# A change to a kernel

A Trainium2 kernel in Tile for eight cores. Each change is traced through the code before it is run; then its result is given, and at the end why.

## The inputs

From the reference program:

~~~python
D_MODEL = 1024
BATCH = 1
SEQ = 2048
DEPTH = 1
CHUNK = 64
N_META = 16
D_CONV = D_MODEL // 2
N_SB_HEADS = 8
SB_HEAD_DIM = 64
D_SB = N_SB_HEADS * SB_HEAD_DIM
D_MIX = D_CONV + D_SB
CONV_WIDTH = 31
Q_BLOCK = 128
D_IN_PROJ = 3 * D_CONV + 4 * D_SB
RMS_EPS = 1e-6
LN_EPS = 1e-5
kernel_name = "hymba_conformer_stickbreaking_trunk"
_drawn_inputs = setup_float32
def setup_float32(seed: int = 0) -> dict:
    key = jax.random.key(0)
    ks = jax.random.split(key, 12)
    f32 = jnp.float32
    nrm = lambda k, shape, s: jax.random.normal(k, shape, f32) * s
    return {
        "x": nrm(ks[0], (BATCH, SEQ, D_MODEL), 1.0),
        "meta_tokens": nrm(ks[1], (N_META, D_MODEL), 1.0),
        "pre_norm_g": 1.0 + nrm(ks[2], (DEPTH, D_MODEL), 0.02),
        "post_norm_g": 1.0 + nrm(ks[3], (DEPTH, D_MODEL), 0.02),
        "w_in": nrm(ks[4], (DEPTH, D_MODEL, D_IN_PROJ), D_MODEL ** -0.5),
        "conv_w": nrm(ks[5], (DEPTH, CONV_WIDTH, D_CONV), CONV_WIDTH ** -0.5),
        "conv_b": nrm(ks[6], (DEPTH, D_CONV), 0.02),
        "conv_ln_g": 1.0 + nrm(ks[7], (DEPTH, D_CONV), 0.02),
        "conv_ln_b": nrm(ks[8], (DEPTH, D_CONV), 0.02),
        "w_pw2": nrm(ks[9], (DEPTH, D_CONV, D_CONV), D_CONV ** -0.5),
        "b_pw2": nrm(ks[10], (DEPTH, D_CONV), 0.02),
        "w_out": nrm(ks[11], (DEPTH, D_MIX, D_MODEL), D_MIX ** -0.5),
    }
def setup_float32(seed=0):
    import zlib
    import numpy as np
    out = dict(_drawn_inputs(seed))
    spreads = {}
    factors = {'post_norm_g': 4.248,
     'conv_b': 3.023,
     'conv_ln_g': 4.783,
     'conv_ln_b': 5.923,
     'b_pw2': 3.341}
    for name, (base, spread) in spreads.items():
        noise = np.random.default_rng([zlib.crc32(name.encode()), seed]).standard_normal(out[name].shape)
        drawn = base * np.exp(spread * noise) if base else spread * noise
        out[name] = __import__('jax').numpy.asarray(drawn.astype(out[name].dtype))
    for name, factor in factors.items():
        out[name] = (out[name] * factor).astype(out[name].dtype)
    return out
def setup_inputs():
    return {k: jnp.asarray(v).astype(jnp.bfloat16) for k, v in setup_float32(0).items()}
~~~

## The kernel

This version passes the check below. Lines that stand in the diff are not repeated here, as marked.

~~~python
import ml_dtypes
import numpy as np
import concourse.bass as bass
from concourse import mybir
DT = mybir.dt
ALU = mybir.AluOpType
AF = mybir.ActivationFunctionType
BF = DT.bfloat16
F32 = DT.float32
GROUPS = [list(range(8))]
NB = 16
A_BLKS = 8
B_BLKS = 7
KPAD = 128
def input_shard_spec():
    return {}
def _bf(a):
    return np.asarray(a, dtype=np.float32).astype(ml_dtypes.bfloat16)
def _consts():
    ident = np.eye(128, dtype=np.float32)
    q = np.arange(128)[:, None]
    k = np.arange(128)[None, :]
    neg = np.where(k < q, 0.0, -30000.0).astype(np.float32)
    m32 = (np.arange(128)[:, None] % 32 == np.arange(32)[None, :]).astype(np.float32)
    ones = np.full((128, 128), 1.0 / 512.0, np.float32)
    cst = np.concatenate([ident, neg, m32, ones], axis=1)
    sel = np.zeros((8, 76, 76), np.float32)
    for r in range(8):
        sel[r] = np.eye(76)
        if r == 0:
            sel[r, 0:30, 0:30] = 0
            for j in range(16):
                sel[r, 60 + j, 14 + j] = 1.0
    return _bf(cst), _bf(sel.reshape(8 * 76, 76))
def kernel(tc, ins, outs):
    nc = tc.nc
    out = outs[0]
    out2 = out[0]
    x = ins["x"][0]
    w_in = ins["w_in"][0]
    cst_np, sel_np = _consts()
    cst_d = nc.inline_tensor(cst_np, name="cst_tab")
    sel_d = nc.inline_tensor(sel_np, name="sel_tab")
    pid = nc.sync.partition_id()
    pidp = nc.gpsimd.partition_id()
    from contextlib import ExitStack
    es = ExitStack()
# ... lines 48 to 56 stand in the diff
    def after(d, first):
        tc.add_manual_dep(d.ins, first.ins.name, mybir.DependencyInfo(mybir.DependencyClass.Sync, mybir.DependencyReason.DATA), reason="dma order")
    warm = t1([1, 8], F32, "warm")
    nc.vector.memset(warm[:], 0.0)
    nc.scalar.activation(out=warm[:], in_=warm[:], func=AF.Sigmoid)
    xo = t1([128, 2, 1024], BF, "xo")
    hm = t1([76, 1024], BF, "hm", "T3")
    xv = x.rearrange("(b r p) d -> p r b d", b=2, r=8, p=128)
    nc.sync.dma_start(out=xo[:, 0, :], in_=xv[:, bass.ds(pid, 1), 0, :].rearrange("p r d -> p (r d)"))
    nc.sync.dma_start(out=xo[:, 1, :], in_=xv[:, bass.ds(pid, 1), 1, :].rearrange("p r d -> p (r d)"))
    nc.sync.dma_start(out=hm[0:30, :], in_=x[bass.ds((pid * 128 + 2018) % 2048, 30), :])
    nc.sync.dma_start(out=hm[30:60, :], in_=x[bass.ds(pid * 128 + 994, 30), :])
    cst = t1([128, 416], BF, "cst")
    nc.scalar.dma_start(out=cst[:], in_=cst_d[:, :])
    ident = cst[:, 0:128]
    negm = cst[:, 128:256]
    m32 = cst[:, 256:288]
    ones = cst[:, 288:416]
    vrow = t1([24, 128], BF, "vrow")
    nc.scalar.dma_start(out=vrow[0:8, :], in_=ins["pre_norm_g"][0].rearrange("(a p) -> a p", p=128))
    nc.scalar.dma_start(out=hm[60:76, :], in_=ins["meta_tokens"][:, :])
    sel = t1([76, 76], BF, "sel")
    nc.sync.dma_start(out=sel[:], in_=sel_d[bass.ds(pid * 76, 76), :])
    for j, nm in enumerate(("conv_b", "conv_ln_g", "conv_ln_b", "b_pw2")):
        nc.gpsimd.dma_start(out=vrow[8 + 4 * j:12 + 4 * j, :], in_=ins[nm][0].rearrange("(a p) -> a p", p=128))
    wnat = t1([31, 512], BF, "wnat")
    nc.gpsimd.dma_start(out=wnat[:], in_=ins["conv_w"][0])
    wglu = t1([128, 8, 1536], BF, "wglu", "G")
    wv_ = w_in.rearrange("(k p) n -> p k n", p=128)
    wqkvg = t1([128, 8, 256], BF, "wqkvg")
    for j in range(4):
        nc.sync.dma_start(out=wqkvg[:, :, 64 * j:64 * j + 64], in_=wv_[:, :, bass.ds(pid * 64 + 1536 + 512 * j, 64)])
    nc.sync.dma_start(out=wglu[:, :, 512:1024], in_=wv_[:, :, 512:1024])
    wpw2 = t1([128, 4, 512], BF, "wpw2")
    pgb = t1([128, 1024], BF, "pgb")
    xr = t1([128, 2, 1024], BF, "xr")
    def late_loads(first):
        after(nc.sync.dma_start(out=wglu[:, :, 1024:1536], in_=wv_[:, :, 1024:1536]), first)
        after(nc.sync.dma_start(out=wpw2[:], in_=ins["w_pw2"][0].rearrange("(k p) n -> p k n", p=128)), first)
        after(nc.sync.dma_start(out=pgb[:], in_=ins["post_norm_g"][0:1, :].to_broadcast([128, 1024])), first)
        for b in range(B_BLKS):
# ... lines 98 to 108 stand in the diff
    rs = t1([128, 3], F32, "rs")
# ... lines 110 to 127 stand in the diff
        for b in range(2):
            pt = PT.tile([128, 8, 128], BF, name="pt", tag="pt")
            for k in range(8):
                nc.tensor.transpose(pt[:, k, :], un[:, b, 128 * k:128 * k + 128], ident)
            lo, hi = (0, 8) if b == 0 else (0, 4)
            nc.vector.tensor_tensor(out=uT[:, b, lo:hi, :], in0=pt[:, lo:hi, :], in1=g8[:, lo:hi].unsqueeze(2).to_broadcast([128, hi - lo, 128]), op=ALU.mult)
            for k in range(hi, 8):
                uT_done = nc.scalar.activation(out=uT[:, b, k, :], in_=pt[:, k, :], func=AF.Copy, scale=g8[:, k:k + 1])
            inc = cc.remote_dma_broadcast_einops(uall[b][:], uT[:, b, :, :].rearrange("p k t -> p (k t)"), remote_sem=cc.sems[b], repeat="R p f -> S p R f")
        for b in range(2):
# ... lines 138 to 159 stand in the diff
            nc.tensor.matmul(pg[:, :, 30:158], w, uT[:, :, k, :], start=False, stop=(k == 7), skip_group_check=True)
        return pg
    def glu_b():
        for cb in range(4):
            pg = glu_mm(512, cb)
            nc.scalar.activation(out=sgb[:, cb, :, :], in_=pg[:], func=AF.Sigmoid)
    def glu_a():
        for cb in range(4):
            pg = glu_mm(0, cb)
            last = nc.vector.tensor_tensor(out=xs[:, cb, :, 0:158], in0=pg[:], in1=sgb[:, cb, :, :], op=ALU.mult)
            yield
# ... lines 171 to 186 stand in the diff
    for r in range(4):
        nc.vector.tensor_copy(wsel[32 * r:32 * r + 32, :, :], wps[32 * r:32 * r + 32, :, :].rearrange("p g (d f) -> p g d f", f=4)[:, :, :, r])
# ... lines 189 to 216 stand in the diff
            if i == 1:
                yield
        nc.scalar.copy(vv[:, 1 + 4 * j:5 + 4 * j, :], pv[:, :, 0:64])
        sg = W2.tile([128, 4, 64], F32, name="sg")
        nc.scalar.activation(out=sg[:], in_=pv[:, :, 64:128], func=AF.Sigmoid)
        nc.vector.tensor_tensor(out=gs[:, 4 * j:4 * j + 4, :], in0=pv[:, :, 64:128], in1=sg[:], op=ALU.mult)
        yield
    NA = 3
# ... lines 225 to 235 stand in the diff
    so_done = {}
    rA = t1([128, 4, 128], BF, "rA")
    rB = t1([128, 4, B_BLKS * 16], BF, "rB")
    rC = t1([128, 4, 128], BF, "rC")
    def chunks(i):
        n = i + 1
        res = []
        while n > 0:
            if n > 4:
                c = 4
            elif n == 4:
                c = 2
            else:
                c = n
# ... lines 250 to 310 stand in the diff
            inc = cc.remote_dma_broadcast_einops(dst, src, remote_sem=recv, rearrange=rearrange, repeat=repeat, sizes=sizes)
            cc.wait_inc(recv, inc, acquire=[dst])
    cT = t1([128, 2, 4, 128], BF, "cT")
    call = t1([128, 8, 512], BF, "call", "WD")
# ... lines 315 to 321 stand in the diff
                                     X[:, g, 320 * cb:320 * cb + 320].rearrange("p (s t) -> p s t", s=2)[:, :, 4 * d:4 * d + 128], start=(d == 0), stop=(d == 7),
                                     tile_position=(0, 32 * g), skip_group_check=True)
# ... lines 324 to 336 stand in the diff
            nc.vector.scalar_tensor_tensor(out=vj[:], in0=mu2[:, 1, 128 * sg_:128 * sg_ + 128], scalar=0.0, in1=ident, op0=ALU.max, op1=ALU.mult, accum_out=vd[:, sg_:sg_ + 1])
# ... lines 338 to 356 stand in the diff
            nc.scalar.activation(out=sl[:, cb, :], in_=yn2[:, cb, :], func=AF.Sigmoid, scale=lng[:, cb:cb + 1], bias=lnb[:, cb:cb + 1])
            nc.vector.tensor_scalar(out=lin[:, cb, :], in0=yn2[:, cb, :], scalar1=lng[:, cb:cb + 1], scalar2=lnb[:, cb:cb + 1], op0=ALU.mult, op1=ALU.add)
        cs = t1([128, 4, 256], BF, "cs")
# ... lines 360 to 366 stand in the diff
            yield
        exch(call[:], cT[:, 1, :, :].rearrange("p c t -> p (c t)"), "c", repeat="R p f -> S p R f")
        yield
# ... lines 370 to 376 stand in the diff
            nc.scalar.activation(out=sg[:], in_=pg[:], func=AF.Sigmoid)
            nc.vector.tensor_tensor(out=gate[:, cb, :, :], in0=pg[:], in1=sg[:], op=ALU.mult)
            yield
        nc.sync.dma_start(out=woc, in_=ins["w_out"][0, 0:512, :].rearrange("(k p) n -> p k n", p=128))
        wosv = ins["w_out"][0, 512:1024, :].rearrange("(h q l) n -> h l q n", h=8, q=4, l=16)
# ... lines 382 to 412 stand in the diff
    yBall_ = t1([128, B_BLKS, 1024], BF, "yBall_", "uall1")
    yAall = yAall_[:]
# ... lines 415 to 460 stand in the diff
~~~

## The check

Each version is built for the chip and then run in the instruction-level simulator with its race detector on. The run must end, and the outputs must be finite and agree with the reference within bounds. A version can fail by a data race, a semaphore race, a deadlock, NaN or inf, wrong values, a read of memory that it has not written, or a refusal by the build. The simulator fills memory that was never written with NaN and refuses most reads of bytes that still belong to an earlier tile. Tile gives a tile its slot at its first write; tiles of one tag take their slots in the order in which the code first writes them, while other ready work may be reordered; a deadlock over slots is found when the kernel is built. The race detector takes semaphore waits and drains, with what follows from them, as order. Queue order serves between TensorE's matmuls and transposes, except in the row-tile case below; on another engine it does not order a compute instruction's write after an earlier compute instruction's read, whatever the distance. It also counts as data races, when nothing orders them, two engines on one PSUM bank and 32-partition quadrant, reads included; two matmuls from different row tiles of one tiling mode into one bank and quadrant; and two Pool instructions in which different Q7 cores both read or both write the same 16 partitions, the cores being counted from each operand's start partition. A wait on an engine's compute instruction covers its earlier compute instructions. Most reads of SBUF or PSUM bytes last written under another tensor's name are refused, padding included.

## Change 1, to the kernel above

~~~diff
--- before.py
+++ after.py
@@ -48,9 +48,11 @@
     P1 = es.enter_context(tc.tile_pool(name="const", bufs=1))
     W3 = es.enter_context(tc.tile_pool(name="work", bufs=3))
     W2 = es.enter_context(tc.tile_pool(name="work2", bufs=2))
-    PZ = es.enter_context(tc.tile_pool(name="pz", bufs=4, space=bass.MemoryType.PSUM))
+    PZ = es.enter_context(tc.tile_pool(name="pz", bufs=2, space=bass.MemoryType.PSUM))
     PT = es.enter_context(tc.tile_pool(name="pt", bufs=2, space=bass.MemoryType.PSUM))
     PO = es.enter_context(tc.tile_pool(name="po", bufs=2, space=bass.MemoryType.PSUM))
+    ET = mybir.EngineType
+    es.enter_context(tc.manual_schedule(engines={ET.PE, ET.Activation, ET.DVE}))
     es.enter_context(nc.allow_non_contiguous_dma(reason="small strided loads"))
     def t1(shape, dt, name, tag=None):
         return P1.tile(shape, dt, name=name, tag=tag or name)
@@ -98,11 +100,11 @@
             after(nc.sync.dma_start(out=xr[16 * b:16 * b + 16, 0, :], in_=x[bass.ds(pid * 16 + 128 * (A_BLKS + b), 16), :]), first)
         after(nc.sync.dma_start(out=xr[:, 1, :], in_=x[128 * 15:2048, :]), first)
     vec = t1([128, 24], F32, "vec")
-    g8 = vec[:, 0:8]
+    g8 = t1([128, 8], F32, "g8")
     convb, lng, lnb, bpw = (vec[:, 8 + 4 * j:12 + 4 * j] for j in range(4))
-    vps = PZ.tile([128, 8], BF, name="vps", tag="z")
+    vps = PZ.tile([128, 8], BF, name="vps", tag="m")
     nc.tensor.transpose(vps[:, :], vrow[0:8, :], ident[0:8, 0:8])
-    nc.scalar.copy(g8, vps[:])
+    nc.scalar.activation(out=g8[:], in_=vps[:], func=AF.Copy, scale=32.0)
     mhalf = t1([128, 4], F32, "mhalf")
     nc.gpsimd.memset(mhalf[:], -0.5)
     ss = t1([128, 3], F32, "ss")
@@ -110,18 +112,20 @@
     un = t1([128, 2, 1024], BF, "un", "T1")
     junkh = t1([128, 1024], BF, "junkh", "T5")
     def rstd(c, m):
-        nc.vector.tensor_scalar(out=rs[0:m, c:c + 1], in0=ss[0:m, c:c + 1], scalar1=1.0 / 1024, scalar2=1e-6, op0=ALU.mult, op1=ALU.add)
-        nc.gpsimd.tensor_tensor(out=rs[0:m, c:c + 1], in0=rs[0:m, c:c + 1], in1=mhalf[0:m, 0:1], op=ALU.pow)
+        nc.vector.tensor_scalar(out=rs[0:m, c:c + 1], in0=ss[0:m, c:c + 1], scalar1=1024e-6, scalar2=None, op0=ALU.add)
+        return nc.gpsimd.tensor_tensor(out=rs[0:m, c:c + 1], in0=rs[0:m, c:c + 1], in1=mhalf[0:m, 0:1], op=ALU.pow)
+    uh = t1([76, 1024], BF, "uh", "T4")
     nc.scalar.activation(out=un[:, 0, :], in_=xo[:, 0, :], func=AF.Square, accum_out=ss[:, 0:1])
     rstd(0, 128)
     nc.vector.scalar_tensor_tensor(out=un[:, 1, :], in0=xo[:, 1, :], scalar=1.0, in1=xo[:, 1, :], op0=ALU.mult, op1=ALU.mult, accum_out=ss[:, 1:2])
     rstd(1, 128)
     nc.scalar.activation(out=junkh[0:76, :], in_=hm[:], func=AF.Square, accum_out=ss[0:76, 2:3])
-    rstd(2, 76)
-    for b in range(2):
-        nc.vector.tensor_scalar(out=un[:, b, :], in0=xo[:, b, :], scalar1=rs[:, b:b + 1], scalar2=None, op0=ALU.mult)
-    uh = t1([76, 1024], BF, "uh", "T4")
+    nc.vector.tensor_scalar(out=un[:, 0, :], in0=xo[:, 0, :], scalar1=rs[:, 0:1], scalar2=None, op0=ALU.mult)
+    rs_done = rstd(2, 76)
+    nc.vector.tensor_scalar(out=un[:, 1, :], in0=xo[:, 1, :], scalar1=rs[:, 1:2], scalar2=None, op0=ALU.mult)
     nc.vector.tensor_scalar(out=uh[:], in0=hm[:], scalar1=rs[0:76, 2:3], scalar2=None, op0=ALU.mult)
+    def late_pool(inst):
+        after(inst, rs_done)
     uT = t1([128, 2, 8, 128], BF, "uT")
     uall = [t1([128, 8, 1024], BF, f"uall{b}") for b in range(2)]
     with tc.collective(replica_groups=GROUPS, shared_outs=[uall[0][:], uall[1][:]], sems=2, stream="u") as cc:
@@ -138,22 +142,22 @@
             cc.wait_inc(cc.sems[b], inc, acquire=[uall[b][:]])
     after(nc.sync.dma_start(out=wglu[:, :, 0:512], in_=wv_[:, :, 0:512]), uT_done)
     uav = [uall[b][:].rearrange("p r (k t) -> p r k t", k=8) for b in range(2)]
-    ph = PZ.tile([128, 8, 60], F32, name="ph", tag="z")
-    pm = PZ.tile([128, 8, 16], F32, name="pm", tag="z")
+    ph = PZ.tile([128, 8, 60], F32, name="ph", tag="m")
+    pm = PZ.tile([128, 8, 16], F32, name="pm", tag="m")
     for k in range(8):
         nc.tensor.matmul(ph[:, k, :], uh[:, 128 * k:128 * k + 128], sel[:, 0:60], start=True, stop=True)
         nc.tensor.matmul(pm[:, k, :], uh[:, 128 * k:128 * k + 128], sel[:, 60:76], start=True, stop=True)
     uhT = t1([128, 8, 60], BF, "uhT")
-    nc.vector.tensor_tensor(out=uhT[:], in0=ph[:], in1=g8.unsqueeze(2).to_broadcast([128, 8, 60]), op=ALU.mult)
+    nc.vector.tensor_tensor(out=uhT[:], in0=ph[:], in1=g8[:].unsqueeze(2).to_broadcast([128, 8, 60]), op=ALU.mult)
     umT = t1([128, 8, 128], BF, "umT")
-    nc.gpsimd.memset(umT[:], 0.0)
-    nc.vector.tensor_tensor(out=umT[:, :, 112:128], in0=pm[:], in1=g8.unsqueeze(2).to_broadcast([128, 8, 16]), op=ALU.mult)
+    late_pool(nc.gpsimd.memset(umT[:], 0.0))
+    nc.vector.tensor_tensor(out=umT[:, :, 112:128], in0=pm[:], in1=g8[:].unsqueeze(2).to_broadcast([128, 8, 16]), op=ALU.mult)
     xs = t1([128, 4, 2, 160], BF, "xs")
-    nc.gpsimd.memset(xs[:, :, :, 158:160], 0.0)
+    late_pool(nc.gpsimd.memset(xs[:, :, :, 158:160], 0.0))
     sgb = t1([128, 4, 2, 158], BF, "sgb")
     X = t1([128, 4, 1280], BF, "X", "X")
     def glu_mm(half, cb):
-        pg = PZ.tile([128, 2, 158], F32, name="pg", tag="z")
+        pg = PZ.tile([128, 2, 158], F32, name="pg", tag="m")
         for k in range(8):
             w = wglu[:, k, half + 128 * cb: half + 128 * cb + 128]
             nc.tensor.matmul(pg[:, :, 0:30], w, uhT[:, k, :].rearrange("p (s t) -> p s t", s=2), start=(k == 0), stop=(k == 7), skip_group_check=True)
@@ -171,16 +175,14 @@
         xf = xs[:].rearrange("p c s t -> p (c s t)")
         for r in range(4):
             for g in range(4):
-                nc.sync.dma_start(out=X[32 * r:32 * r + 32, g, 0:1276], in_=xf[32 * g:32 * g + 32, r:r + 1276])
+                q = nc.sync if r < 2 else nc.scalar
+                q.dma_start(out=X[32 * r:32 * r + 32, g, 0:1276], in_=xf[32 * g:32 * g + 32, r:r + 1276])
         late_loads(last)
         yield
     glu_b()
-    vps2 = PZ.tile([128, 24], BF, name="vps2", tag="z")
-    nc.tensor.transpose(vps2[:, :], vrow[:], ident[0:24, 0:24])
-    nc.scalar.copy(vec[:, 8:24], vps2[:, 8:24])
     wrep = t1([31, 16, 4, 32], BF, "wrep", "T2")
-    nc.gpsimd.tensor_copy(wrep[:], wnat[:].rearrange("p (g c) -> p g c", c=32).unsqueeze(2).to_broadcast([31, 16, 4, 32]))
-    wps = PZ.tile([128, 16, 32], F32, name="wps", tag="z")
+    late_pool(nc.gpsimd.tensor_copy(wrep[:], wnat[:].rearrange("p (g c) -> p g c", c=32).unsqueeze(2).to_broadcast([31, 16, 4, 32])))
+    wps = PZ.tile([128, 16, 32], F32, name="wps", tag="m")
     for g in range(16):
         nc.tensor.matmul(wps[:, g, :], wrep[:, g, :, :].rearrange("p f c -> p (f c)"), ident[0:31, 0:32], start=True, stop=True)
     wsel = t1([128, 16, 8], BF, "wsel")
@@ -189,28 +191,33 @@
     WD = t1([128, 128, 32], BF, "WD", "WD")
     nc.gpsimd.tensor_tensor(out=WD[:], in0=wsel[:].rearrange("p g d -> p (g d)").unsqueeze(2).to_broadcast([128, 128, 32]),
                             in1=m32.unsqueeze(1).to_broadcast([128, 128, 32]), op=ALU.mult)
+    vps2 = PZ.tile([128, 24], BF, name="vps2", tag="m")
+    nc.tensor.transpose(vps2[:, :], vrow[:], ident[0:24, 0:24])
+    nc.scalar.copy(vec[:, 8:24], vps2[:, 8:24])
     qk = t1([128, 2048], BF, "qk")
     kT = t1([128, KPAD + 2048], BF, "kT")
     after(nc.gpsimd.memset(kT[64:128, :], 0.0), uT_done)
     vv = t1([128, 17, 64], BF, "vv")
     gs = t1([128, 16, 64], BF, "gs")
-    pkm = PZ.tile([128, 16], F32, name="pkm", tag="z")
+    pkm = PZ.tile([128, 16], F32, name="pkm", tag="m")
     for k in range(8):
         nc.tensor.matmul(pkm[0:64, :], wqkvg[:, k, 64:128], umT[:, k, 112:128], start=(k == 0), stop=(k == 7))
     nc.vector.tensor_copy(kT[0:64, 112:128], pkm[0:64, :])
-    pvm = PZ.tile([128, 64], F32, name="pvm", tag="z")
+    pvm = PZ.tile([128, 64], F32, name="pvm", tag="m")
     for k in range(8):
         nc.tensor.matmul(pvm[:], umT[:, k, :], wqkvg[:, k, 128:192], start=(k == 0), stop=(k == 7))
     nc.vector.tensor_copy(vv[:, 0, :], pvm[:])
     def proj(j):
         b, r0 = j // 2, 4 * (j % 2)
-        pq = PZ.tile([128, 512], F32, name="pq", tag="z")
+        pq = PZ.tile([128, 512], F32, name="pq", tag="m")
         for k in range(8):
             nc.tensor.matmul(pq[:], wqkvg[:, k, 0:128], uav[b][:, r0:r0 + 4, k, :], start=(k == 0), stop=(k == 7))
+            if k == 3:
+                yield
         nc.vector.tensor_copy(kT[0:64, KPAD + 512 * j:KPAD + 512 * j + 512], pq[64:128, :])
         nc.scalar.copy(qk[:, 512 * j:512 * j + 512], pq[:])
         yield
-        pv = PZ.tile([128, 4, 128], F32, name="pv", tag="z")
+        pv = PZ.tile([128, 4, 128], F32, name="pv", tag="m")
         for i in range(4):
             for k in range(8):
                 nc.tensor.matmul(pv[:, i, :], uav[b][:, r0 + i, k, :], wqkvg[:, k, 128:256], start=(k == 0), stop=(k == 7))
@@ -225,11 +232,11 @@
     abufs = []
     for i in range(NA):
         ab = t1([128, KPAD + 2048], BF, f"ab{i}")
-        nc.gpsimd.memset(ab[:, 0:112], 0.0)
+        late_pool(nc.gpsimd.memset(ab[:, 0:112], 0.0))
         abufs.append(ab)
     PB = [t1([128, 2072], F32, f"PB{i}") for i in range(2)]
     for pb_ in PB:
-        nc.gpsimd.memset(pb_[:, 2064:2065], 1.0)
+        late_pool(nc.gpsimd.memset(pb_[:, 2064:2065], 1.0))
     sA = t1([64, 8, 128], BF, "sA")
     sB = t1([64, 8, B_BLKS * 16], BF, "sB")
     sC = t1([16, 4, 128], BF, "sC")
@@ -250,61 +257,73 @@
             res.append(c)
             n -= c
         return res
-    def attn(i):
-        ab = abufs[i % NA]
-        o = PO.tile([128, 64], F32, name="o", tag="o")
+    class Chunk:
+        pass
+    seq = []
+    for i in range(NB):
         hi = KPAD + 128 * (i + 1)
-        Pb = PB[i % 2]
-        base = hi - 2064
-        top = True
         cl = chunks(i)
-        nmm = i + 2
         done = 0
         for ci, n in enumerate(cl):
-            last = ci == len(cl) - 1
-            lo_b = hi - 128 * n
-            lo = lo_b - 16 if last else lo_b
-            w = hi - lo
-            z = PZ.tile([128, 512], F32, name="z", tag="z")
-            nc.tensor.matmul(z[:, 0:w], qk[:, 128 * i:128 * i + 128], kT[:, lo:hi], start=True, stop=not top, skip_group_check=True)
-            if top:
-                nc.tensor.matmul(z[:, w - 128:w], ident, negm, start=False, stop=True, skip_group_check=True)
-            s = W3.tile([128, 512], F32, name="s")
-            nc.scalar.activation(out=s[:, 0:w], in_=z[:, 0:w], func=AF.Sigmoid, scale=-0.125)
-            a0, a1 = lo - base, hi - base
-            nc.vector.tensor_tensor_scan(out=Pb[:, a0:a1][:, ::-1], data0=s[:, 0:w][:, ::-1], data1=s[:, 0:w][:, ::-1],
-                                         initial=(1.0 if top else Pb[:, a1:a1 + 1]), op0=ALU.mult, op1=ALU.bypass)
-            nc.gpsimd.tensor_tensor(out=ab[:, lo:hi], in0=Pb[:, a0 + 1:a1 + 1], in1=Pb[:, a0:a1], op=ALU.subtract)
-            b0 = lo_b // 128 - (1 if last else 0)
-            nb = n + (1 if last else 0)
-            pt = PT.tile([128, 8, 128], BF, name="pt", tag="pt")
-            for j in range(nb):
-                nc.tensor.transpose(pt[:, j, :], ab[:, 128 * (b0 + j):128 * (b0 + j) + 128], ident)
-            aT = W3.tile([128, 5, 128], BF, name="aT")
-            nc.scalar.copy(aT[:, 0:nb, :], pt[:, 0:nb, :])
-            for j in range(nb):
-                nc.tensor.matmul(o[:], aT[:, j, :], vv[:, b0 + j, :], start=(done == 0), stop=(done == nmm - 1))
-                done += 1
-            hi = lo_b
-            top = False
-            if not last:
-                yield
-        sg = W2.tile([128, 64], BF, name="so")
-        so_done[i] = nc.vector.tensor_tensor(out=sg[:], in0=o[:], in1=gs[:, i, :], op=ALU.mult)
+            c = Chunk()
+            c.i, c.first, c.last, c.hi = i, ci == 0, ci == len(cl) - 1, hi
+            c.lo_b = hi - 128 * n
+            c.lo = c.lo_b - 16 if c.last else c.lo_b
+            c.w = c.hi - c.lo
+            c.base = KPAD + 128 * (i + 1) - 2064
+            c.b0 = c.lo_b // 128 - (1 if c.last else 0)
+            c.nb = n + (1 if c.last else 0)
+            c.j0, done = done, done + c.nb
+            seq.append(c)
+            hi = c.lo_b
+    oblk = {}
+    def st_z(c):
+        z = PZ.tile([128, 512], F32, name="z", tag="z")
+        nc.tensor.matmul(z[:, 0:c.w], qk[:, 128 * c.i:128 * c.i + 128], kT[:, c.lo:c.hi], start=True, stop=not c.first, skip_group_check=True)
+        if c.first:
+            nc.tensor.matmul(z[:, c.w - 128:c.w], ident, negm, start=False, stop=True, skip_group_check=True)
+        c.s = W3.tile([128, 512], F32, name="s")
+        nc.scalar.activation(out=c.s[:, 0:c.w], in_=z[:, 0:c.w], func=AF.Sigmoid, scale=-0.125)
+    def st_scan(c):
+        ab, Pb = abufs[c.i % NA], PB[c.i % 2]
+        a0, a1 = c.lo - c.base, c.hi - c.base
+        s = c.s
+        nc.vector.tensor_tensor_scan(out=Pb[:, a0:a1][:, ::-1], data0=s[:, 0:c.w][:, ::-1], data1=s[:, 0:c.w][:, ::-1],
+                                     initial=(1.0 if c.first else Pb[:, a1:a1 + 1]), op0=ALU.mult, op1=ALU.bypass)
+        nc.gpsimd.tensor_tensor(out=ab[:, c.lo:c.hi], in0=Pb[:, a0 + 1:a1 + 1], in1=Pb[:, a0:a1], op=ALU.subtract)
+    def st_T(c):
+        ab = abufs[c.i % NA]
+        pt = PT.tile([128, 8, 128], BF, name="pt", tag="pt")
+        for j in range(c.nb):
+            nc.tensor.transpose(pt[:, j, :], ab[:, 128 * (c.b0 + j):128 * (c.b0 + j) + 128], ident)
+        c.aT = W3.tile([128, 5, 128], BF, name="aT")
+        nc.scalar.copy(c.aT[:, 0:c.nb, :], pt[:, 0:c.nb, :])
+    def st_av(c):
+        if c.first:
+            oblk[c.i] = PO.tile([128, 512], F32, name="ob", tag="o")
+        o = oblk[c.i][:, 0:64]
+        for j in range(c.nb):
+            nc.tensor.matmul(o, c.aT[:, j, :], vv[:, c.b0 + j, :], start=(c.j0 + j == 0), stop=(c.last and j == c.nb - 1))
+    def st_so(c):
+        i = c.i
+        c.so = W2.tile([128, 64], BF, name="so")
+        so_done[i] = nc.vector.tensor_tensor(out=c.so[:], in0=oblk[i][:, 0:64], in1=gs[:, i, :], op=ALU.mult)
+    def st_ps(c):
+        i = c.i
+        obt = oblk[i][:].bitcast(BF)
         if i < 15:
-            ps = PO.tile([64, 128], BF, name="ps", tag="o")
-            nc.tensor.transpose(ps[:], sg[:], ident)
+            ps = obt[0:64, 128:256]
+            nc.tensor.transpose(ps, c.so[:], ident)
             if i < A_BLKS:
-                nc.scalar.copy(sA[:, i, :], ps[:])
+                nc.scalar.copy(sA[:, i, :], ps)
             else:
                 b = i - A_BLKS
-                nc.scalar.copy(sB[:, :, 16 * b:16 * b + 16], ps[:].rearrange("d (s t) -> d s t", t=16))
+                nc.scalar.copy(sB[:, :, 16 * b:16 * b + 16], ps.rearrange("d (s t) -> d s t", t=16))
         else:
-            ps = PO.tile([16, 4, 128], BF, name="ps", tag="o")
+            ps = obt[0:16, 128:640].rearrange("l (q t) -> l q t", q=4)
             for q in range(4):
-                nc.tensor.transpose(ps[:, q, :], sg[:, 16 * q:16 * q + 16], ident)
-            nc.vector.tensor_copy(sC[:], ps[:])
-        yield
+                nc.tensor.transpose(ps[:, q, :], c.so[:, 16 * q:16 * q + 16], ident)
+            nc.vector.tensor_copy(sC[:], ps)
     def exch(dst, src, stream, rearrange=None, repeat=None, sizes=None):
         with tc.collective(replica_groups=GROUPS, shared_outs=[dst], sems=1, stream=stream) as cc:
             (recv,) = cc.sems
@@ -315,7 +334,7 @@
     def conv_path():
         yy = t1([128, 4, 2, 256], BF, "yy", "T1")
         for cb in range(4):
-            pc = PZ.tile([128, 2, 128], F32, name="pc", tag="z")
+            pc = PZ.tile([128, 2, 128], F32, name="pc", tag="m")
             for d in range(8):
                 for g in range(4):
                     nc.tensor.matmul(pc[32 * g:32 * g + 32, :, :], WD[:, (cb * 4 + g) * 8 + d, :],
@@ -324,13 +343,13 @@
             nc.scalar.activation(out=yy[:, cb, 0, :], in_=pc[:].rearrange("p s t -> p (s t)"), func=AF.Identity, bias=convb[:, cb:cb + 1])
             nc.scalar.activation(out=yy[:, cb, 1, :], in_=pc[:].rearrange("p s t -> p (s t)"), func=AF.Square, bias=convb[:, cb:cb + 1])
             yield
-        pst = PZ.tile([128, 2, 256], F32, name="pst", tag="z")
+        pst = PZ.tile([128, 2, 256], F32, name="pst", tag="m")
         for cb in range(4):
             nc.tensor.matmul(pst[:].rearrange("p a t -> p (a t)"), ones, yy[:, cb, :, :].rearrange("p a t -> p (a t)"), start=(cb == 0), stop=(cb == 3))
-        mu2 = t1([128, 2, 256], F32, "mu2")
+        mu2 = t1([128, 3, 256], F32, "mu2")
+        nc.scalar.copy(mu2[:, 2, :], pst[:, 0, :])
         nc.scalar.activation(out=mu2[:, 0, :], in_=pst[:, 0, :], func=AF.Square)
         nc.vector.tensor_tensor(out=mu2[:, 1, :], in0=pst[:, 1, :], in1=mu2[:, 0, :], op=ALU.subtract)
-        yield
         vd = t1([128, 2], F32, "vd")
         vj = t1([128, 128], BF, "vj")
         for sg_ in range(2):
@@ -338,19 +357,22 @@
         vr = t1([128, 2], F32, "vr")
         nc.vector.tensor_scalar(out=vr[:], in0=vd[:], scalar1=1e-5, scalar2=None, op0=ALU.add)
         nc.gpsimd.tensor_tensor(out=vr[:], in0=vr[:], in1=mhalf[:, 0:2], op=ALU.pow)
+        yield
         nc.vector.tensor_scalar(out=vr[:], in0=vr[:], scalar1=512.0, scalar2=None, op0=ALU.mult)
         dd = t1([128, 2, 2, 128], BF, "dd")
         for sg_ in range(2):
             nc.vector.tensor_scalar(out=dd[:, 0, sg_, :], in0=ident, scalar1=vr[:, sg_:sg_ + 1], scalar2=None, op0=ALU.mult)
             nc.vector.scalar_tensor_tensor(out=dd[:, 1, sg_, :], in0=ident, scalar=vr[:, sg_:sg_ + 1], in1=dd[:, 0, sg_, :], op0=ALU.mult, op1=ALU.subtract)
-        prl = PZ.tile([128, 256], F32, name="prl", tag="z")
+        prl = PZ.tile([128, 256], F32, name="prl", tag="m")
         for h in range(2):
             nc.tensor.matmul(prl[:], ones, dd[:, h, :, :].rearrange("p s t -> p (s t)"), start=(h == 0), stop=(h == 1))
         yield
         yn = t1([128, 4, 256], F32, "yn", "T2")
-        nc.vector.tensor_tensor(out=yn[:], in0=yy[:, :, 0, :], in1=pst[:, 0, :].unsqueeze(1).to_broadcast([128, 4, 256]), op=ALU.subtract)
+        nc.vector.tensor_tensor(out=yn[:], in0=yy[:, :, 0, :], in1=mu2[:, 2, :].unsqueeze(1).to_broadcast([128, 4, 256]), op=ALU.subtract)
+        yield
         yn2 = t1([128, 4, 256], BF, "yn2", "T3")
         nc.vector.tensor_tensor(out=yn2[:], in0=yn[:], in1=prl[:].unsqueeze(1).to_broadcast([128, 4, 256]), op=ALU.mult)
+        yield
         sl = t1([128, 4, 256], BF, "sl", "T4")
         lin = t1([128, 4, 256], BF, "lin", "T5")
         for cb in range(4):
@@ -360,7 +382,7 @@
         nc.vector.tensor_tensor(out=cs[:], in0=lin[:], in1=sl[:], op=ALU.mult)
         yield
         for co in range(4):
-            pp = PZ.tile([128, 2, 128], F32, name="pp", tag="z")
+            pp = PZ.tile([128, 2, 128], F32, name="pp", tag="m")
             for k in range(4):
                 nc.tensor.matmul(pp[:], wpw2[:, k, 128 * co:128 * co + 128], cs[:, k, :], start=(k == 0), stop=(k == 3))
             nc.vector.scalar_tensor_tensor(out=cT[:, :, co, :], in0=pp[:], scalar=bpw[:, co:co + 1], in1=gate[:, co, :, :], op0=ALU.add, op1=ALU.mult)
@@ -370,7 +392,7 @@
     gate = t1([128, 4, 2, 128], BF, "gate")
     def gate_path():
         for cb in range(4):
-            pg = PZ.tile([128, 2, 128], F32, name="pgt", tag="z")
+            pg = PZ.tile([128, 2, 128], F32, name="pgt", tag="m")
             for k in range(8):
                 nc.tensor.matmul(pg[:], wglu[:, k, 1024 + 128 * cb:1024 + 128 * cb + 128], uT[:, :, k, :], start=(k == 0), stop=(k == 7))
             sg = W2.tile([128, 2, 128], F32, name="sgt")
@@ -382,31 +404,36 @@
         for h in range(8):
             nc.sync.dma_start(out=wos[16 * h:16 * h + 16, :, :], in_=wosv[h])
         yield
-    def outproj(m, cl, rs_, xres, y, start_after):
-        pz = [PZ.tile([128, 512], F32, name="po", tag="z") for _ in range(2)]
+    def outproj(m, cl, rs_, xres, y, res):
+        pz = [PZ.tile([128, 512], F32, name="po", tag="m") for _ in range(2)]
         for k in range(4):
             for h in range(2):
-                mm = nc.tensor.matmul(pz[h][0:m, :], cl(k), woc[:, k, 512 * h:512 * h + 512], start=(k == 0), stop=False)
-                if k == 0:
-                    after(mm, start_after)
-        for k in range(4):
-            for h in range(2):
+                nc.tensor.matmul(pz[h][0:m, :], cl(k), woc[:, k, 512 * h:512 * h + 512], start=(k == 0), stop=False)
+            if k == 1:
+                yield
+        yield
+        for h in range(2):
+            for k in range(4):
                 nc.tensor.matmul(pz[h][0:m, :], rs_[:, k, :], wos[:, k, 512 * h:512 * h + 512], start=False, stop=(k == 3))
+            if h == 0 and y is yA:
+                yield
         sq = W2.tile([128, 2], F32, name="sq")
         tt = W2.tile([128, 1024], BF, name="tt")
         for h in range(2):
             nc.scalar.activation(out=tt[0:m, 512 * h:512 * h + 512], in_=pz[h][0:m, :], func=AF.Square, accum_out=sq[0:m, h:h + 1])
-        r = W2.tile([128, 2], F32, name="rr")
-        nc.vector.tensor_tensor(out=r[0:m, 0:1], in0=sq[0:m, 0:1], in1=sq[0:m, 1:2], op=ALU.add)
-        nc.vector.tensor_scalar(out=r[0:m, 1:2], in0=r[0:m, 0:1], scalar1=1.0 / 1024, scalar2=1e-6, op0=ALU.mult, op1=ALU.add)
-        nc.gpsimd.tensor_tensor(out=r[0:m, 1:2], in0=r[0:m, 1:2], in1=mhalf[0:m, 0:1], op=ALU.pow)
+        r = W2.tile([128, 1], F32, name="rr")
+        nc.vector.tensor_scalar(out=r[0:m, :], in0=sq[0:m, 0:1], scalar1=sq[0:m, 1:2], scalar2=1024e-6, op0=ALU.add, op1=ALU.add)
+        nc.gpsimd.tensor_tensor(out=r[0:m, :], in0=r[0:m, :], in1=mhalf[0:m, 0:1], op=ALU.pow)
+        if y is yA:
+            yield
         y = tt if y is None else y
-        nc.vector.scalar_tensor_tensor(out=tt[0:m, 0:512], in0=pz[0][0:m, :], scalar=r[0:m, 1:2], in1=pgb[0:m, 0:512], op0=ALU.mult, op1=ALU.mult)
-        nc.scalar.activation(out=tt[0:m, 512:1024], in_=pz[1][0:m, :], func=AF.Copy, scale=r[0:m, 1:2])
-        nc.vector.tensor_tensor(out=y[:, 0:512], in0=tt[0:m, 0:512], in1=xres[:, 0:512], op=ALU.add)
+        nc.scalar.activation(out=tt[0:m, 512:1024], in_=pz[1][0:m, :], func=AF.Copy, scale=r[0:m, 0:1])
+        nc.vector.scalar_tensor_tensor(out=tt[0:m, 0:512], in0=pz[0][0:m, :], scalar=r[0:m, 0:1], in1=pgb[0:m, 0:512], op0=ALU.mult, op1=ALU.mult)
+        nc.vector.tensor_tensor(out=y[0:m, 0:512], in0=tt[0:m, 0:512], in1=xres[:, 0:512], op=ALU.add)
         nc.vector.tensor_tensor(out=tt[0:m, 512:1024], in0=tt[0:m, 512:1024], in1=pgb[0:m, 512:1024], op=ALU.mult)
-        nc.vector.tensor_tensor(out=y[:, 512:1024], in0=tt[0:m, 512:1024], in1=xres[:, 512:1024], op=ALU.add)
-        return y
+        nc.vector.tensor_tensor(out=y[0:m, 512:1024], in0=tt[0:m, 512:1024], in1=xres[:, 512:1024], op=ALU.add)
+        res.append(y)
+        yield
     yA = t1([128, 1024], BF, "yA")
     yB = t1([B_BLKS * 16, 1024], BF, "yB")
     yAall_ = t1([128, 8, 1024], BF, "yAall_", "uall0")
@@ -415,46 +442,84 @@
     yBall = yBall_[:]
     cB = t1([128, 4, B_BLKS, 16], BF, "cB")
     callv = call[:].rearrange("p r (c t) -> p r c t", c=4)
+    wo = t1([128, 8, 1024], BF, "wo", "G")
+    woc, wos = wo[:, 0:4, :], wo[:, 4:8, :]
     def drain(g):
         for _ in g:
             pass
-    def out_a():
-        outproj(128, lambda k: cT[:, 0, k, :], rA[:], xo[:, 0, :], yA[:], so_done[7])
+    def copy_c():
+        nc.gpsimd.tensor_copy(cB[:], callv[:, 0:B_BLKS, :, bass.ds(pidp * 16, 16)].rearrange("p b c t -> p c b t"))
+        nc.vector.tensor_scalar(out=pgb[:], in0=pgb[:], scalar1=32.0, scalar2=None, op0=ALU.mult)
+        yield
+    def send_a():
+        exch(rA[:], sA[:].rearrange("d s t -> d (s t)"), "s", rearrange="R (q l) (S f) -> S (R l) q f", sizes={"q": 4, "l": 16})
+        yield
+    def send_b():
+        exch(rB[:], sB[:].rearrange("d s t -> d (s t)"), "s", rearrange="R (q l) (S f) -> S (R l) q f", sizes={"q": 4, "l": 16})
+        yield
+    def send_c():
+        exch(rC[:].rearrange("p q t -> p (q t)"), sC[:].rearrange("l q t -> l (q t)"), "s", repeat="R l f -> S (R l) f")
+        yield
+    def send_ya():
         exch(yAall, yA[:], "y", repeat="R p f -> S p R f")
         nc.sync.dma_start(out=out2[0:1024, :].rearrange("(r p) d -> p r d", p=128), in_=yAall)
         yield
-    def copy_c():
-        nc.gpsimd.tensor_copy(cB[:], callv[:, 0:B_BLKS, :, bass.ds(pidp * 16, 16)].rearrange("p b c t -> p c b t"))
-        yield
-    wo = t1([128, 8, 1024], BF, "wo", "G")
-    woc, wos = wo[:, 0:4, :], wo[:, 4:8, :]
-    pr = [proj(j) for j in range(4)]
-    fill = [pr[1], glu_a(), pr[2], gate_path(), pr[3], conv_path(), copy_c(), out_a()]
-    def step():
-        while fill:
-            try:
-                next(fill[0])
-                return
-            except StopIteration:
-                fill.pop(0)
-    drain(pr[0])
-    for i in range(NB):
-        if i in (4, 8, 12):
-            drain(pr[i // 4])
-        if i == 15:
-            while fill:
-                step()
-        for _ in attn(i):
-            if i < 15:
-                step()
-        if i == 7:
-            exch(rA[:], sA[:].rearrange("d s t -> d (s t)"), "s", rearrange="R (q l) (S f) -> S (R l) q f", sizes={"q": 4, "l": 16})
-        if i == 14:
-            exch(rB[:], sB[:].rearrange("d s t -> d (s t)"), "s", rearrange="R (q l) (S f) -> S (R l) q f", sizes={"q": 4, "l": 16})
-            outproj(B_BLKS * 16, lambda k: cB[:, k, :, :].rearrange("p b t -> p (b t)"), rB[:], xr[0:B_BLKS * 16, 0, :], yB[:], so_done[14])
-            exch(yBall, yB[:], "y", repeat="R (b t) f -> S (R t) b f", sizes={"b": B_BLKS, "t": 16})
-            nc.sync.dma_start(out=out2[1024:1024 + 128 * B_BLKS, :].rearrange("(b p) d -> p b d", p=128), in_=yBall)
-    exch(rC[:].rearrange("p q t -> p (q t)"), sC[:].rearrange("l q t -> l (q t)"), "s", repeat="R l f -> S (R l) f")
-    yC = outproj(128, lambda k: callv[:, 7, k, :], rC[:], xr[:, 1, :], None, so_done[15])
-    nc.sync.dma_start(out=out2[1920:2048, :], in_=yC[:])
+    def send_yb():
+        exch(yBall, yB[:], "y", repeat="R (b t) f -> S (R t) b f", sizes={"b": B_BLKS, "t": 16})
+        nc.sync.dma_start(out=out2[1024:1024 + 128 * B_BLKS, :].rearrange("(b p) d -> p b d", p=128), in_=yBall)
+        yield
+    resC = []
+    P = [proj(j) for j in range(4)]
+    GA, GT, CV = glu_a(), gate_path(), conv_path()
+    OA = outproj(128, lambda k: cT[:, 0, k, :], rA[:], xo[:, 0, :], yA, [])
+    OB = outproj(B_BLKS * 16, lambda k: cB[:, k, :, :].rearrange("p b t -> p (b t)"), rB[:], xr[0:B_BLKS * 16, 0, :], yB, [])
+    OC = outproj(128, lambda k: callv[:, 7, k, :], rC[:], xr[:, 1, :], None, resC)
+    CC, SA, SB, SC, SYA, SYB = copy_c(), send_a(), send_b(), send_c(), send_ya(), send_yb()
+    plan = {}
+    def put(t0, g, n):
+        for k in range(n):
+            plan.setdefault(t0 + k, []).append(g)
+    put(0, P[1], 4)
+    put(4, GA, 5)
+    put(8, P[2], 4)
+    put(12, CV, 9)
+    put(17, P[3], 4)
+    put(21, GT, 5)
+    put(18, SA, 1)
+    put(25, CV, 5)
+    put(32, CC, 1)
+    put(32, OA, 5)
+    put(37, SYA, 1)
+    put(43, SB, 1)
+    put(44, OB, 2)
+    put(46, OB, 1)
+    put(47, SYB, 1)
+    put(48, SC, 1)
+    put(49, OC, 3)
+    LT = 2
+    LA = 3
+    drain(P[0])
+    nch = len(seq)
+    for t in range(nch + LA + 4):
+        if t < nch:
+            st_z(seq[t])
+        if 0 <= t - LA < nch:
+            st_av(seq[t - LA])
+        p = t - LA - 1
+        if 0 <= p < nch and seq[p].last:
+            st_ps(seq[p])
+        for g in plan.pop(t, ()):
+            next(g, None)
+        if t < nch:
+            st_scan(seq[t])
+        if 0 <= t - LA < nch and seq[t - LA].last:
+            st_so(seq[t - LA])
+        if 0 <= t - LT < nch:
+            st_T(seq[t - LT])
+    for t in sorted(plan):
+        for g in plan[t]:
+            next(g, None)
+    for g in [*P, GA, GT, CV, CC, OA, OB, OC, SA, SB, SC, SYA, SYB]:
+        assert next(g, None) is None
+    nc.sync.dma_start(out=out2[1920:2048, :], in_=resC[0][:])
     es.close()
~~~

### Trace

1. Hunks in order.
 - Pool `PZ` goes from 4 buffers to 2, now with two tags `z` and `m`; `manual_schedule` covers PE, Activation and DVE.
 - `g8` becomes its own tile, scaled by 32; `rstd` changes algebra; `uh` moves up; `late_pool` adds dependencies on `rs_done`.
 - `ph`, `pm`, `pg`, `wps`, `pkm`, `pvm`, `pq`, `pv` move to tag `m`; half of the `X` loads go to the scalar queue; `vps2` moves down.
 - `attn` splits into `st_z`, `st_scan`, `st_T`, `st_av`, `st_so`, `st_ps`; `o` and `ps` share one bank, `ob`.
 - The convolution gains `mu2[:, 2, :]` and new yields; `outproj` becomes a generator without `start_after`; `pgb` is scaled by 32.
 - The `fill` list becomes the `plan` table.

2. PSUM space. `PZ` has two tags times 2 buffers of at most one bank (`ph` is 8*60*4 = 1920 B, `pq` is 2048 B), so 4 banks. `PT` holds 2 (8*128*2 = 2048 B) and `PO` 2. The total is 8 banks, which fits. In SBUF, `mu2` adds 1 KiB and `g8` a pad; the printed tiles add up to roughly 180 KiB, far below the limit.

3. Norm algebra. `rs = (ss + 1024e-6)^-0.5` equals the old rstd divided by 32, and `g8 = 32*gain` restores it in `uT`, `uhT` and `umT`. In `outproj`, `r` is likewise short by 32, and `pgb` is multiplied by 32 in `copy_c` at t=32, before `OA` in the same list. Both halves are multiplied by `pgb`. The factor is exact in bf16. Values agree.

4. Moved bytes. `vec[:, 0:8]` is no longer written; are they read? All remaining slices start at 8, written by `nc.scalar.copy(vec[:, 8:24], ...)` before the convolution, and `g8` has its own writer. `mu2[:, 2, :]` is written from `pst` before `yn` reads it. Both close.

5. Chunk count. `chunks` yields 1,1,1,2,2,2,2,3,3,3,3,4,4,4,4,5 for i=0..15: 44 chunks. Block 7 ends at index 13, block 14 at 38, block 15 at 43. `st_ps` runs four steps after the chunk index: t=17, 42, 47. `SA` is at 18, `SB` at 43, `SC` at 48, each after its `sA`, `sB` or `sC` is complete.

6. Projections against use. `P[1]` runs t=0..3, with `qk` at t=1 and `vv` at t=3; block 4 begins at index 5. `P[2]` runs 8..11; block 8 begins at 14. `P[3]` runs 17..20; block 12 begins at 27. All writers precede readers in program order.

7. Yield counts. `proj` has 4 (k==3, after copies, i==1, end). `glu_a` has 5. `gate_path` has 5. `conv_path` has 4 for `pc`, then pow, `prl`, `yn`, `yn2`, `cs`, 4 for `pp` and 1 for `exch`: 14, against 9+5. `OA` has 5; `OB` and `OC` have 3. The t=51 step of `OC` lies beyond the loop range of 51, and the leftover loop over `sorted(plan)` runs it, filling `resC` before the last DMA. No step is missing.

8. Can two `m` slots deadlock under fixed engine order? A cycle needs an allocation ahead of the release it waits for. At startup `ph` and `pm` are the two, after `vps` is copied. At t=16 `pst` is fully read within the step. At t=17 `CV` takes `prl`, then `P[3]` takes `pq`; t=18 releases `pq`; at t=19 `CV` comes first and reads `prl` in `yn2`, then `pv` is taken. `GT` and the `pp` steps hold one tile within a step. `OA` holds both over 32..36, where the only other item is `CC`, which has no PSUM. `OB` holds both over 44..46 and `OC` from 49, with only sends beside them. No allocation precedes a needed release.

9. Other slots. `s` lives within one t; `z` likewise. `pt` is copied in its own step. `aT` is made at t and consumed at t+1, with 3 slots. `so` is made at t and used at t+1, with 2. For `PO`, `oblk[2]` is first written at t=5, and `oblk[0]` is last read by the `st_ps` copy at t=4. With blocks of one chunk that is the tightest case, and it still points backward. `tt` is used three times in 2 slots; `OC` follows `OA`'s final use.

10. `ob` bank. `o` takes fp32 columns 0..63, bytes 0..255. `ps` is bf16 columns 128..255, bytes 256..511, or up to 1279 for i=15. A transpose clears the bank's written bits, which the Trainium skill's PSUM page states; does that harm `o`? The last matmul of `o` and the read in `st_so` come before, and the transpose needs `c.so`, so it is ordered after the DVE read. The bank then has PE, then ACT (DVE for i=15), with the data dependence between. Innermost runs of 128 bf16 are even and aligned.

11. Attention accumulation. `start` is only at `c.j0 + j == 0` and `stop` on the last tile of the last chunk; blocks sit in alternate banks, so no other start strikes the open group. `Pb` column 2064 is the memset 1.0, and `a1` is 2064 for a first chunk; later chunks take `Pb[:, a1:a1 + 1]` from the preceding scan. `ab` columns 0..111 are zeroed and 112..127 written by the last chunk. Nothing is read unwritten.

12. Engine legality. The `rr` `tensor_scalar` takes a [P,1] fp32 pointer and an immediate, which the VectorE pages permit. Pool touches only SBUF. `yn` reads SBUF operands instead of PSUM.

13. Added and removed dependencies. `late_pool` edges go to `rs_done`, an earlier Pool instruction, so they add no cycle; removing `start_after` leaves the reads of `rA`, `rB` and `rC` tracked by data. `pst` is read by ACT, ACT and DVE; the DVE read also needs `mu2[:, 0, :]` from the last ACT read, so those readers are in order.

14. Collectives. `c` is sent at t=29 after `pp`, `CC` reads `call` at 32, `woc` and `wos` load at t=25 after the last `wglu` use at 24. `yAall` reuses `uall0`, whose readers end with `P[1]`; `yBall` reuses `uall1`, whose readers end at t=20. All cores run the same order. The unprinted body of the collective helper is unchanged.

15. Forecast. No fault follows from the printed lines. The riskiest new access is the `ps` transpose into the bank of `o`, closed by the dependence through `c.so`; next is the two-slot tag `m` around t=17..19, closed by `pst` being fully read at t=16 and `pq` being released at t=18. A pass is expected.

Verdict before the run: it passes the check (chance of passing: 77 in 100).

### Result

The version passed the check.

## Why change 1 passed

A near version deadlocked:

~~~text
concourse.bass_interp.DeadlockException: Deadlock detected!
Tile wo_386 (needed by I-1358, InstDMACopy from kernel.py::402) is waiting for a slot of tag 'G' of pool 'const' (bufs=1); all of that tag's slots are held by wglu_140.
Tile prl_1112 (needed by I-1113, InstMatmult from kernel.py::368) is waiting for a slot of tag 'm' of pool 'pz' (bufs=2); all of that tag's slots are held by pq_1084, pst_1046.
If the tiles on a line above must be live at the same time, raise bufs= for their tag or give some of them another tag.
Core 0, ins I-1114, InstMatmult from kernel.py::368 deadlocked waiting for instruction I-1113, InstMatmult from kernel.py::368 to start in instruction I-1114
[cut]
~~~

From that version to this one:

~~~diff
--- before.py
+++ after.py
@@ -347,6 +347,6 @@
         for cb in range(4):
             nc.tensor.matmul(pst[:].rearrange("p a t -> p (a t)"), ones, yy[:, cb, :, :].rearrange("p a t -> p (a t)"), start=(cb == 0), stop=(cb == 3))
-        yield
-        mu2 = t1([128, 2, 256], F32, "mu2")
+        mu2 = t1([128, 3, 256], F32, "mu2")
+        nc.scalar.copy(mu2[:, 2, :], pst[:, 0, :])
         nc.scalar.activation(out=mu2[:, 0, :], in_=pst[:, 0, :], func=AF.Square)
         nc.vector.tensor_tensor(out=mu2[:, 1, :], in0=pst[:, 1, :], in1=mu2[:, 0, :], op=ALU.subtract)
@@ -369,5 +369,5 @@
         yield
         yn = t1([128, 4, 256], F32, "yn", "T2")
-        nc.vector.tensor_tensor(out=yn[:], in0=yy[:, :, 0, :], in1=pst[:, 0, :].unsqueeze(1).to_broadcast([128, 4, 256]), op=ALU.subtract)
+        nc.vector.tensor_tensor(out=yn[:], in0=yy[:, :, 0, :], in1=mu2[:, 2, :].unsqueeze(1).to_broadcast([128, 4, 256]), op=ALU.subtract)
         yield
         yn2 = t1([128, 4, 256], BF, "yn2", "T3")
@@ -483,5 +483,5 @@
     put(4, GA, 5)
     put(8, P[2], 4)
-    put(12, CV, 11)
+    put(12, CV, 9)
     put(17, P[3], 4)
     put(21, GT, 5)
~~~

The easiest place to break was the new two-slot PSUM tag `m` under `manual_schedule(engines={ET.PE, ET.Activation, ET.DVE})`, which, as the block below bears out, keeps program order on those engines. A tile whose slot is released only by work later on its own engine, or by work on another engine that must wait for such work, can never start.

The convolution crosses `proj(3)` there. At t=16 `pst` is written, and its three reads follow in the same step: `nc.scalar.copy(mu2[:, 2, :], pst[:, 0, :])`, the `Square`, and the `subtract`. So at t=17 its slot is free for `prl`, and `CV` stands before `P[3]` in the list, so `prl` is placed before `pq`. `pq` is copied out at t=18 and `prl` is read by `yn2` at t=19, before `pv` needs a slot.

The near version yielded after the `pst` matmuls and let `yn` read `pst` itself. `P[3]` took `pq` at t=17, and at t=18 `prl` found, as the message says, "held by pq_1084, pst_1046". The rest of the `pq` matmuls stood behind the `prl` matmul on PE. The `yn` read, on DVE, stood behind the `kT` copy of t=18, which waits for `pq`, so neither slot could be released. The line about `wo` and `wglu` is likely a knock-on: the `wglu` readers of `gate_path` come after the stuck matmul. The rule comes from the code's slot count and order, and the message shows the block.

On a chip. No chip run of this version is shown, and a pass in the simulator leaves that open.

The trace in hindsight. The forecast was right, and step 8 decided it: it placed `prl` before `pq` at t=17, with `pst` already read at t=16. Step 2 is false in "roughly 180 KiB, far below the limit": the printed SBUF tiles, each tag at its largest, come to about 203 KiB per partition against the 208 KiB usable that the Trainium skill gives. The fit is therefore narrow, and the build's acceptance settles it. Step 14 is false where it calls the collective helper's body unprinted: `exch` is printed whole, its head in the diff and its last two lines in the kernel, and the change leaves it as it was. The counts in steps 5 and 7 (44 chunks, 14 yields of `conv_path`, range ending at t=50) recount correctly.

To carry over. When generators are interleaved in a fixed engine order over a two-slot PSUM tag, list step by step which tiles are still to be read, and check that each new tile's slot is freed by work earlier in that order. A late read such as `yn` reading `pst` holds a slot across every yield between.
